# A change to a kernel

A Trainium2 kernel in Tile. Each change is traced through the code before it is run; then its result is given, and at the end why.

## The inputs

From the reference program:

~~~python
D_MODEL = 2048
BATCH = 1
SEQ = 256
DEPTH = 1
DEC_BATCH = 8
DEC_SEQ = 4
PAST_LEN = 2048
PAGE_SIZE = 128
G_RWKV = D_MODEL // 2
G_CONV = D_MODEL - G_RWKV
HEAD_SIZE = 64
N_HEADS = G_RWKV // HEAD_SIZE
CONV_GROUP = 64
N_CONV_GROUPS = G_CONV // CONV_GROUP
CONV_W = 3
D_FF = ((8 * D_MODEL // 3 + 255) // 256) * 256
LORA_DECAY = max(32, int(round(1.8 * D_MODEL ** 0.5 / 32)) * 32)
LORA_ICLR = max(32, int(round(1.8 * D_MODEL ** 0.5 / 32)) * 32)
LORA_MV = max(32, int(round(1.3 * D_MODEL ** 0.5 / 32)) * 32)
LORA_GATE = max(32, int(round(0.6 * D_MODEL ** 0.8 / 32)) * 32)
RMS_EPS = 1e-6
GN_EPS = 64e-5
kernel_name = 'hymba_rwkv7_shortconv_convffn_adaln_step'
~~~

The reference program's inputs, by name, type and shape:

~~~text
x_prompt: float32 [1, 256, 2048]
x_sample: float32 [8, 4, 2048]
c_prompt: float32 [1, 2048]
c_sample: float32 [8, 2048]
state_wkv: float32 [1, 8, 16, 64, 64]
state_shift: float32 [1, 8, 2048]
state_conv: float32 [1, 8, 2, 1024]
state_ffn: float32 [1, 8, 2, 11264]
ada_w: float32 [1, 2048, 12288]
ada_b: float32 [1, 12288]
norm_g: float32 [1, 2, 2048]
final_norm_g: float32 [2048]
w_in: float32 [1, 2048, 6144]
mu_x: float32 [1, 4, 2048]
mu_rkv: float32 [1, 3, 1024]
decay_w0: float32 [1, 1024]
decay_lora1: float32 [1, 2048, 96]
decay_lora2: float32 [1, 96, 1024]
iclr_a0: float32 [1, 1024]
iclr_lora1: float32 [1, 2048, 96]
iclr_lora2: float32 [1, 96, 1024]
gate_lora1: float32 [1, 2048, 256]
gate_lora2: float32 [1, 256, 1024]
vres_v0: float32 [0, 1024]
vres_lora1: float32 [0, 2048, 64]
vres_lora2: float32 [0, 64, 1024]
k_k: float32 [1, 1024]
k_a: float32 [1, 1024]
r_k: float32 [1, 16, 64]
ln_x_w: float32 [1, 1024]
ln_x_b: float32 [1, 1024]
conv_w: float32 [1, 3, 1024]
w_out: float32 [1, 2048, 2048]
ffn_up: float32 [1, 2048, 11264]
ffn_conv: float32 [1, 3, 11264]
ffn_down: float32 [1, 5632, 2048]
~~~

## The kernel

This version passes the check below. Parts that the changes do not touch are left out, as marked.

~~~python
from contextlib import ExitStack
import numpy as np
import concourse.bass as bass
import concourse.tile as tile
from concourse import mybir
from concourse._compat import with_exitstack
F32 = mybir.dt.float32
F32R = mybir.dt.float32r
AF = mybir.ActivationFunctionType
ALU = mybir.AluOpType
PSUM = bass.MemoryType.PSUM
P = 128
D = 2048
KT = D // P
G = 1024
F = 5632
NF = F // P
HS = 64
NP = G // P
T0 = 256
NB = 8
TS = 4
NT = T0 + NB * TS
NL = T0 + NB * (TS + 1)
LW = NL + 2
NC = T0 + 2 + NB * (TS + 2)
CL = 64
RMS_EPS = 1e-6
GN_EPS = 64e-5
DECAY = float(np.exp(-0.5))
SH1, SC1, GA1, SH2, SC2, GA2 = range(6)
_CONST_COLS = [('ident', 128), ('ones', 128), ('blk', 128), ('i2', 64), ('ctr', 128), ('map', 128), ('mas', 128),
               ('bm', 8), ('scan', 288)]
CO = {}
# ... lines 35 to 38 left out
NCONST = _off
def shape_constants():
    c = np.zeros((P, NCONST), np.float32)
    def put(name, a):
        o, w = CO[name]
        c[:, o:o + w] = a
# ... lines 45 to 64 left out
def kernel_body(ctx, tc, i, o):
    nc = tc.nc
    V, S, E, GP = nc.vector, nc.scalar, nc.tensor, nc.gpsimd
    MUL, ADD, SUB = ALU.mult, ALU.add, ALU.subtract
    def pool(name, bufs=1, space=None, **kw):
        return tc.tile_pool(name=name, bufs=bufs, reuse_waits="tile", **({'space': space} if space else {}), **kw)
# ... lines 71 to 74 left out
    def work_pools(nraw, products=True):
        st = ExitStack()
        cur['raw'] = st.enter_context(pool("rawp", nraw, side="right"))
        if products:
            cur['hl'] = st.enter_context(pool("hlp", 3, side="right"))
            cur['acc'] = st.enter_context(pool("accp", 3, PSUM))
            cur['wk'] = st.enter_context(pool("wkp", 4, PSUM))
        return st
    work = work_pools(5)
    con = cst.tile([P, NCONST], F32, name="con")
    def C(name):
        a, w = CO[name]
        return con[:, a:a + w]
    ident = C('ident')
    def bank(tag="wk"):
        return cur['wk'].tile([P, 512], F32, tag=tag, name=tag)
    def accbank():
        return cur['acc'].tile([P, 512], F32, tag="acc", name="acc")
    def adabank():
        return adap.tile([P, 512], F32, tag="ada", name="ada")
    def rawtile():
        return cur['raw'].tile([P, 2048], F32, tag="raw", name="raw")
    def ex(ap, n):
        return ap.rearrange("p (a z) -> p a z", z=1).broadcast_to([ap.shape[0], ap.shape[1], n])
    def exf(ap, n):
        return ap.rearrange("p (z a) -> p z a", z=1).broadcast_to([ap.shape[0], n, ap.shape[1]])
    def split(raw, k):
        n = raw.shape[2]
        hi = cur['hl'].tile([P, 1024], F32R, tag="whi", name="whi")[:, :k * n].rearrange("p (k n) -> p k n", n=n)
        lo = cur['hl'].tile([P, 1024], F32R, tag="wlo", name="wlo")[:, :k * n].rearrange("p (k n) -> p k n", n=n)
        S.copy(hi, raw)
        V.tensor_tensor(lo, raw, hi.bitcast(F32), SUB)
        return hi, lo
    def split_act(hi, lo, src):
        S.copy(hi, src)
        V.tensor_tensor(lo, src, hi.bitcast(F32), SUB)
    def mm3(acc, wh, wl, xh, xl, start, stop):
        E.matmul(acc, wh, xh, start=start, stop=False)
        E.matmul(acc, wh, xl, start=False, stop=False)
        E.matmul(acc, wl, xh, start=False, stop=stop)
    def load_piece(src, k0, nk, c0, ncol):
        raw = rawtile().rearrange("p (k n) -> p k n", k=nk)
        cur['ld'] = nc.sync.dma_start(raw, src[k0 * P:(k0 + nk) * P, c0:c0 + ncol].rearrange("(k p) n -> p k n", p=P))
        return raw
    actH = actp.tile([P, KT, NL], F32R, name="actH")
    actL = actp.tile([P, KT, NL], F32R, name="actL")
    vec = cst.tile([P, 552], F32, name="vec")
    cT = cst.tile([P, KT, 32], F32, name="cT")
    modT = cst.tile([P, 6, KT, 9], F32, name="modT")
    gmT = cst.tile([P, KT, 9], F32, name="gmT")
    shO = cst.tile([P, 9, KT], F32, name="shO")
    coO = cst.tile([P, 18, NP], F32, name="coO")
    omka = cst.tile([P, NP], F32, name="omka")
    actx = ctx.enter_context(ExitStack())
    Ap = actx.enter_context(pool("Ap"))
    A = Ap.tile([P, 24, LW], F32, name="A")
    gln = Ap.tile([P, 4, NT], F32R, name="l1h")
    glo = Ap.tile([P, 4, NT], F32R, name="l1l")
    setup = ExitStack()
    sp = setup.enter_context(pool("setup", side="right"))
    if True:
        rows = sp.tile([P, 7, P], F32, name="rows")
        V.memset(cT, 0.0)
        def ldrows(r0, slot, src, q=GP):
            n = src.shape[0]
            q.dma_start(rows[r0:r0 + n, slot, :], src)
# ... lines 141 to 145 left out
        nc.sync.dma_start(xs[1], i['x_prompt'][0, 128:256])
        nc.sync.dma_start(xs[2][:32], i['x_sample'].rearrange("b t d -> (b t) d"))
        ldrows(0, 0, i['norm_g'][0].rearrange("l (k x) -> (l k) x", x=P))
        ldrows(48, 0, i['mu_x'][0, 0:3].rearrange("l (k x) -> (l k) x", x=P))
        ldrows(0, 1, i['ada_b'][0].rearrange("(k x) -> k x", x=P))
        ldrows(32, 0, i['final_norm_g'].rearrange("(k x) -> k x", x=P))
        ldrows(0, 3, i['state_shift'][0].rearrange("b (k x) -> (b k) x", x=P))
        ldrows(0, 2, i['mu_rkv'][0].rearrange("l (k x) -> (l k) x", x=P))
        ldrows(24, 2, i['decay_w0'][0].rearrange("(k x) -> k x", x=P))
        ldrows(32, 2, i['iclr_a0'][0].rearrange("(k x) -> k x", x=P))
        ldrows(40, 2, i['k_k'][0].rearrange("(k x) -> k x", x=P))
        ldrows(48, 2, i['k_a'][0].rearrange("(k x) -> k x", x=P))
        ldrows(56, 2, i['r_k'][0].rearrange("(k h) x -> k (h x)", h=2))
        ldrows(64, 2, i['ln_x_w'][0].rearrange("(k x) -> k x", x=P))
        ldrows(72, 2, i['ln_x_b'][0].rearrange("(k x) -> k x", x=P))
        ldrows(80, 2, i['conv_w'][0].rearrange("l (k x) -> (l k) x", x=P))
        ldrows(0, 4, i['state_conv'][0].rearrange("b l (k x) -> (b l k) x", x=P))
        cs = sp.tile([P, 2, P], F32, name="cs")
        S.activation(cs[:, 0], rows[:, 5], AF.Silu)
        S.activation(cs[:16, 1], rows[:16, 6], AF.Silu)
        tc.keep_in_program_order(S.preload_act_table_set('natural_log_exp_and_others'))
        ps = bank()
        E.transpose(ps[:, 0:128], cs[:, 0], ident)
        E.transpose(ps[:, 128:144], cs[:16, 1], ident[:16, :16])
        V.tensor_copy(cT[:, :, 1:9], ps[:, 0:128].rearrange("p (b k) -> p k b", k=KT))
        V.tensor_copy(cT[:, :, 0], ps[:, 128:144])
    g1v, g2v, gfv = vec[:, 0:16], vec[:, 16:32], vec[:, 32:48]
    muxv = vec[:, 48:96]
    adabv = vec[:, 96:192]
    murkv = vec[:, 192:216]
    w0v, a0v, kkv, kav, rkv_, lnw, lnb = (vec[:, 216 + 8 * n:224 + 8 * n] for n in range(7))
    cwv = vec[:, 272:296]
    shT = vec[:, 296:424]
    coT = vec[:, 424:552]
    ada_sb = cst.tile([P, 512], F32, name="ada_sb")
    def ada_vector(m):
        ps = adabank()
        for k in range(KT):
            raw = rawtile()
            nc.sync.dma_start(raw, i['ada_w'][0, k * P:(k + 1) * P, m * D:(m + 1) * D])
            for g in range(4):
                E.matmul(ps[32 * g:32 * g + 32], cT[:, k, :], raw[:, 512 * g:512 * g + 512],
                         start=(k == 0), stop=(k == KT - 1))
            if k < KT - 1:
                yield
        S.copy(ada_sb, ps)
        pt = adabank()
        for j in range(4):
            E.transpose(pt[:, j * P:(j + 1) * P], ada_sb[:, j * P:(j + 1) * P], ident)
        ptv = pt.rearrange("p (j g c) -> p j g c", g=4, c=32)
        for j in range(4):
            V.tensor_tensor(modT[:, m].rearrange("p (g j) c -> p j g c", j=4)[:, j], ptv[:, j, :, 0:9],
                            ex(adabv[:, m * KT:(m + 1) * KT].rearrange("p (g j) -> p j g", j=4)[:, j], 9), ADD)
        yield
    def ada_block(ms, k0, nk):
        ps = adabank()
        nb = 2 * nk // 4
        for mb in range(nb):
            mg = ms if nb == 1 else ms[mb:mb + 1]
            kc = 16 // (len(mg) * nk)
            for q in range(KT // kc):
                raw = rawtile().rearrange("p (m k n) -> p m k n", m=len(mg), k=kc)
                for mi, m in enumerate(mg):
                    nc.sync.dma_start(raw[:, mi], i['ada_w'][0, q * kc * P:(q + 1) * kc * P,
                                                             m * D + k0 * P:m * D + (k0 + nk) * P]
                                      .rearrange("(k p) n -> p k n", p=P))
                for kk in range(kc):
                    k = kc * q + kk
                    for g in range(4):
                        E.matmul(ps[32 * g:32 * g + 32, mb * P:(mb + 1) * P], cT[:, k, :],
                                 raw[:, g // nk, kk, g % nk * P:(g % nk + 1) * P], start=(k == 0), stop=(k == KT - 1))
                if mb < nb - 1 or q < KT // kc - 1:
                    yield
        V.tensor_copy(ada_sb[:, :nb * P], ps[:, :nb * P])
        pt = adabank()
        for mb in range(nb):
            E.transpose(pt[:, mb * P:mb * P + P], ada_sb[:, mb * P:mb * P + P], ident)
        ptv = pt[:, 0:nb * P].rearrange("p (k c) -> p k c", c=32)
        for mi, m in enumerate(ms):
            V.tensor_tensor(modT[:, m, k0:k0 + nk, :], ptv[:, mi * nk:(mi + 1) * nk, 0:9],
                            ex(adabv[:, m * KT + k0:m * KT + k0 + nk], 9), ADD)
        yield
    def chain(gens):
        for g in gens:
            yield from g
    done = [0]
    def step(g):
        if g is rest:
            done[0] += 1
        next(g, None)
    def rest_until(n):
        while done[0] < n:
            step(rest)
    def drain(g):
        for _ in g:
            pass
    def rsqrt_col(q, w, n=1):
        v, r, t, u = (q[:w, n * c:n * c + n] for c in range(4))
        V.tensor_scalar(v, v, 1.0 / D, RMS_EPS, MUL, ADD)
        S.activation(r, v, AF.Ln)
        S.activation(r, r, AF.Exp, scale=-0.5)
        V.tensor_tensor(t, r, r, MUL)
        V.tensor_tensor(t, t, v, MUL)
        V.tensor_scalar(t, t, -0.5, 1.5, MUL, ADD)
        V.tensor_tensor(u, r, t, MUL)
    def rms_scale(pl, ps):
        v = pl.tile([P, NT], F32, tag="rms", name="rms_v", bufs=4)
        rs = pl.tile([P, NT], F32, tag="rms", name="rms_r", bufs=4)
        t = pl.tile([P, NT], F32, tag="rms", name="rms_t", bufs=4)
        V.tensor_scalar(v, ps[:, :NT], 1.0 / D, RMS_EPS, MUL, ADD)
        S.activation(t, v, AF.Ln)
        S.activation(rs, t, AF.Exp, scale=-0.5)
        V.tensor_tensor(t, rs, rs, MUL)
        V.tensor_tensor(t, t, v, MUL)
        V.tensor_scalar(t, t, -0.5, 1.5, MUL, ADD)
        V.tensor_tensor(rs, rs, t, MUL)
        return rs
    def samp5(ap):
        return ap.rearrange("p (b t) -> p b t", t=5)[:, :, 1:5]
    def s4(ap):
        return ap.rearrange("p (b t) -> p b t", t=4)
    def s6(ap):
        return ap.rearrange("p (b t) -> p b t", t=6)
    rest = chain([ada_vector(m) for m in (GA1, SC2, SH2, GA2)])
    dr = ctx.enter_context(pool("dr", 1, bass.MemoryType.DRAM))
    dX = dr.tile([P, KT, NT], F32, name="dX")
    with actx:
        w_in = i['w_in'][0]
        with pool("x1") as xp:
            xT = xp.tile([P, KT, NT], F32, name="xT")
            L1 = xp.tile([P, 4, NL], F32, name="L1")
            rs = xp.tile([P, NT], F32, name="rs")
            psr = accbank()
            m = xp.tile([P, 12], F32, name="m")
            V.memset(m[:, 2:3], 1.0)
            for n, (a, w) in enumerate(((0, 128), (128, 128), (256, 32))):
                S.activation(xT[:w, 8:].rearrange("p k t -> p (k t)")[:, :D], xs[n][:w], AF.Square,
                             accum_out=m[:w, n:n + 1])
            rsqrt_col(m, P, 3)
            for n, (a, w) in enumerate(((0, 128), (128, 128), (256, 32))):
                dg = xp.tile([P, P], F32, tag="dg", name="dg", bufs=3)
                V.tensor_scalar(dg[:w, :w], ident[:w, :w], m[:w, 9 + n:10 + n], None, MUL)
                E.matmul(psr[:, a:a + w], C('ones')[:w], dg[:w, :w], start=True, stop=True)
            S.copy(rs, psr[:, :NT])
            for k in range(KT):
                ps = bank()
                for n, (a, w) in enumerate(((0, 128), (128, 128), (256, 32))):
                    E.transpose(ps[:, a:a + w], xs[n][:w, k * P:(k + 1) * P], ident[:w, :w])
                if k > 9:
                    S.copy(xT[:, k], ps[:, :NT])
                else:
                    V.tensor_copy(xT[:, k], ps[:, :NT])
            def turn_rows(*slots):
                ps = bank()
                off = 0
                for slot in slots:
                    n, c = ((96, 0), (96, 96), (104, 192), (128, 296), (128, 424))[slot]
                    tr = E.transpose(ps[:, off:off + n], rows[:n, slot], ident[:n, :n])
                    if slot in (2, 4):
                        tc.keep_in_program_order(tr)
                    V.tensor_copy(vec[:, c:c + n], ps[:, off:off + n])
                    off += n
            turn_rows(0, 1, 3)
            GP.memset(A[:, :, 1:2], 0.0)
            def make_h(k0, nk):
                hs = []
                ks = slice(k0, k0 + nk)
                V.scalar_tensor_tensor(gmT[:, ks], modT[:, SC1, ks], 1.0, ex(g1v[:, ks], 9), ADD, MUL)
                for k in range(k0, k0 + nk):
                    xn = xp.tile([P, NT], F32, tag="e", name="xn", bufs=5)
                    V.tensor_tensor(xn, xT[:, k], rs, MUL)
                    hf = xp.tile([P, LW], F32, tag="hf", name="hf", bufs=6)
                    GP.memset(hf[:, 0:2], 0.0)
                    S.activation(hf[:, 2:258], xn[:, 0:256], AF.Identity, scale=gmT[:, k, 0:1],
                                 bias=modT[:, SH1, k, 0:1])
                    hsv = samp5(hf[:, 258:LW])
                    V.tensor_tensor(hsv, s4(xn[:, 256:NT]), ex(gmT[:, k, 1:9], 4), MUL)
                    V.tensor_tensor(hsv, hsv, ex(modT[:, SH1, k, 1:9], 4), ADD)
                    GP.tensor_copy(hf[:, 258:LW].rearrange("p (b t) -> p b t", t=5)[:, :, 0],
                                   shT.rearrange("p (b k) -> p b k", k=KT)[:, :, k])
                    split_act(actH[:, k], actL[:, k], hf[:, 2:LW])
                    GP.tensor_copy(shO[:, 0:1, k], hf[:, 257:258])
                    GP.tensor_copy(shO[:, 1:9, k], hf[:, 258:LW].rearrange("p (b t) -> p b t", t=5)[:, :, 4])
                    hs.append(hf)
                return hs
            def lora1_k(k, kk, nk, hf, wv, ps):
                xx = xp.tile([P, NL], F32, tag="xe", name="xx", bufs=4)
                V.tensor_tensor(xx, hf[:, 1:LW - 1], hf[:, 2:LW], SUB)
                wh, wl = wv
                for n, cols in enumerate(((0,), (1,), (2, 3))):
                    xi = xp.tile([P, NL], F32, tag="xe", name="xi", bufs=4)
                    V.scalar_tensor_tensor(xi, xx, muxv[:, n * KT + k:n * KT + k + 1], hf[:, 2:LW], MUL, ADD)
                    xh = xp.tile([P, NL], F32R, tag="xh", name="xh", bufs=3)
                    xl = xp.tile([P, NL], F32R, tag="xl", name="xl", bufs=3)
                    split_act(xh, xl, xi)
                    for cidx in cols:
                        a = (0, 96, 192, 320)[cidx]
                        w = 96 if cidx < 2 else 128
                        mm3(ps[cidx][:w, :NL], wh[:, kk % 2, a:a + w], wl[:, kk % 2, a:a + w], xh, xl,
                            kk == 0, kk == nk - 1)
            blocks = [(0, 2), (2, 2), (4, 4), (8, 4), (12, 4)]
            drain(ada_block([SC1, SH1], *blocks[0]))
            hn = make_h(*blocks[0])
            ada = chain([ada_block([SC1, SH1], *b) for b in blocks[1:]])
            plan = ((2, 2, 1), (4, 3, 0), (2, 2, 2, 2, 0, 0), (2, 2, 2, 2, 0, 0))
            count = 0
            for bi, (k0, nk) in enumerate(blocks):
                hs = hn
                last = bi == len(blocks) - 1
                width, part = 2048 // nk, 1024 // nk
                npc = 3 * G // width
                for nb in range(npc):
                    raw = load_piece(w_in, k0, nk, nb * width, width)
                    for ct in range(width // P):
                        cw = ct * P % part
                        if cw == 0:
                            hv, lv = split(raw[:, :, ct * P:ct * P + part], nk)
                        cw = slice(cw, cw + P)
                        acc = accbank()
                        for kk in range(nk):
                            mm3(acc[:, :NL], hv[:, kk, cw], lv[:, kk, cw],
                                actH[:, k0 + kk], actL[:, k0 + kk], kk == 0, kk == nk - 1)
                        t = nb * width // P + ct
                        if bi == 0:
                            S.copy(A[:, t, 2:LW], acc[:, :NL])
                        else:
                            V.tensor_tensor(A[:, t, 2:LW], acc[:, :NL], A[:, t, 2:LW], ADD)
                    if bi == 0 and nb == 0:
                        nc.sync.dma_start(con[:, 2 * P:], i['consts'][:, 2 * P:])
                        turn_rows(2, 4)
                        V.tensor_scalar(omka, kav, -1.0, 1.0, MUL, ADD)
                        setup.close()
                    for _ in range(0 if last else plan[bi][nb]):
                        step(ada)
                        count += 1
                        if count == 2 * (k0 + nk - blocks[0][1] + blocks[bi + 1][1]):
                            hn = make_h(*blocks[bi + 1])
                    if last and nb == 2:
                        with tc.issue_after(cur['ld'].ins):
                            nc.sync.dma_start(dX, xT)
                    if nb == 0:
                        raw = rawtile()
                        rw = raw[:, :nk * 448].rearrange("p (k n) -> p k n", k=nk)
                        for name, a, w in (('decay_lora1', 0, 96), ('iclr_lora1', 96, 96), ('gate_lora1', 192, 256)):
                            nc.sync.dma_start(rw[:, :, a:a + w], i[name][0][k0 * P:(k0 + nk) * P]
                                              .rearrange("(k p) n -> p k n", p=P))
                        lps = [bank() for _ in range(4)]
                        for kk in range(nk):
                            if kk % 2 == 0:
                                lwv = split(rw[:, kk:kk + 2], 2)
                            lora1_k(k0 + kk, kk, nk, hs[kk], lwv, lps)
                        for cidx in range(4):
                            w = 96 if cidx < 2 else 128
                            if bi == 0:
                                S.copy(L1[:w, cidx], lps[cidx][:w, :NL])
                            else:
                                V.tensor_tensor(L1[:w, cidx], lps[cidx][:w, :NL], L1[:w, cidx], ADD)
            def compact(dst, src, func):
                S.activation(dst[:, 0:T0], src[:, 0:T0], func)
                S.activation(s4(dst[:, T0:NT]), samp5(src[:, T0:NL]), func)
            for cidx, func in ((0, AF.Tanh), (1, AF.Copy), (2, AF.Sigmoid), (3, AF.Sigmoid)):
                w = 96 if cidx < 2 else P
                f = xp.tile([P, NT], F32, tag="e", name="l1f", bufs=5)
                compact(f[:w], L1[:w, cidx], func)
                split_act(gln[:w, cidx], glo[:w, cidx], f[:w])
        work.close()
        work = work_pools(4)
        Bp = actx.enter_context(pool("Bp"))
        XA = Bp.tile([P, NP, NT], F32, name="XA")
        XB = Bp.tile([P, NP, NT], F32, name="XB")
        pend = Bp.tile([P, NP, 12], F32, name="pend")
        dN = dr.tile([NP, 4, P, CL], F32, name="dN")
        dNs = dr.tile([2, NP, 32, TS], F32, name="dNs")
        dT = dr.tile([2, 32, 32, 32], F32, name="dT")
        dTT = dr.tile([2, 2, 32, 32, 32], F32, name="dTT")
        dTs = dr.tile([2, NP, 32, TS], F32, name="dTs")
        LO, HI = slice(0, CL), slice(CL, P)
        half = (LO, HI)
        i2 = C('i2')
        def v5(ap):
            return ap.rearrange("p (c t) -> p c t", t=CL)
        def slot(n, p):
            return A[:, n * NP + p, 2:2 + NT]
        with pool("tm1") as wp:
            ocv = wp.tile([P, NP, NT], F32, name="ocv")
            UL = wp.tile([P, 32, 32], F32, name="UL")
            ULs = wp.tile([P, TS, TS], F32, name="ULs")
            TL = wp.tile([P, 32, 32], F32, name="TL")
            TTL = wp.tile([P, 32, 32], F32, name="TTL")
            TTs = wp.tile([P, TS, TS], F32, name="TTs")
            def e_tile(name):
                return wp.tile([P, NT], F32, tag="e", name=name, bufs=8)
            def lerp(n, p):
                t = n * NP + p
                d = wp.tile([P, NL], F32, tag="ld", name="ld", bufs=2)
                V.tensor_tensor(d, A[:, t, 1:LW - 1], A[:, t, 2:LW], SUB)
                mu = murkv[:, t:t + 1]
                V.scalar_tensor_tensor(A[:, t, 2:2 + T0], d[:, 0:T0], mu, A[:, t, 2:2 + T0], MUL, ADD)
                d2 = wp.tile([P, NB * TS], F32, tag="ld2", name="ld2", bufs=2)
                V.scalar_tensor_tensor(s4(d2), samp5(d[:, T0:NL]), mu, samp5(A[:, t, 2 + T0:LW]), MUL, ADD)
                GP.tensor_copy(A[:, t, 2 + T0:2 + NT], d2)
            def lora2():
                raw = rawtile().rearrange("p (n x) -> p n x", n=2)
                for n, name in enumerate(('decay_lora2', 'iclr_lora2')):
                    nc.sync.dma_start(raw[:96, n], i[name][0])
                for n, dst, b in ((0, XA, w0v), (1, XB, a0v)):
                    hi = cur['hl'].tile([P, 1024], F32R, tag="whi", name="whi")
                    lo = cur['hl'].tile([P, 1024], F32R, tag="wlo", name="wlo")
                    split_act(hi[:96], lo[:96], raw[:96, n])
                    for p in range(NP):
                        ps = bank()
                        c = slice(p * P, (p + 1) * P)
                        mm3(ps[:, :NT], hi[:96, c], lo[:96, c], gln[:96, n], glo[:96, n], True, True)
                        S.activation(dst[:, p], ps[:, :NT], AF.Sigmoid, bias=b[:, p:p + 1])
            def first(p):
                sg, a = XA[:, p], XB[:, p]
                r, k = slot(0, p), slot(1, p)
                kk = e_tile("kk")
                S.activation(kk, k, AF.Square, scale=kkv[:, p:p + 1])
                ps = bank()
                E.matmul(ps[:, :NT], C('blk'), kk, start=True, stop=True)
                rn = e_tile("rn")
                V.tensor_scalar(rn, ps[:, :NT], 1e-24, None, ALU.max)
                r0 = e_tile("r0")
                S.activation(r0, rn, AF.Ln)
                S.activation(r0, r0, AF.Exp, scale=-0.5)
                V.tensor_tensor(rn, rn, r0, MUL)
                V.tensor_tensor(rn, rn, r0, MUL)
                V.tensor_scalar(rn, rn, -0.5, 1.5, MUL, ADD)
                V.tensor_tensor(rn, rn, r0, MUL)
                cs_, cx, pin, ipv = e_tile("cs"), e_tile("cx"), e_tile("pin"), e_tile("ipv")
                V.tensor_tensor_scan(cs_, C('scan'), sg, 0.0, MUL, ADD)
                V.tensor_tensor(cx, cs_, sg, SUB)
                S.activation(pin, cs_, AF.Exp, scale=-DECAY)
                S.activation(ipv, cs_, AF.Exp, scale=DECAY)
                S.activation(cx, cx, AF.Exp, scale=-DECAY)
                V.scalar_tensor_tensor(kk, k, kkv[:, p:p + 1], rn, MUL, MUL)
                V.scalar_tensor_tensor(XA[:, p], kk, -1.0, cx, MUL, MUL)
                V.tensor_tensor(kk, kk, a, MUL)
                V.tensor_scalar(a, a, kav[:, p:p + 1], omka[:, p:p + 1], MUL, ADD)
                V.tensor_tensor(k, k, a, MUL)
                V.tensor_tensor(XB[:, p], kk, ipv, MUL)
                V.tensor_tensor(k, k, ipv, MUL)
                V.tensor_tensor(r, r, pin, MUL)
                GP.tensor_copy(pend[:, p, 0:4], v5(pin[:, :T0])[:, :, CL - 1])
                GP.tensor_copy(pend[:, p, 4:12], s4(pin[:, T0:])[:, :, TS - 1])
                nt = wp.tile([P, 4, CL], F32, tag="nt", name="nt", bufs=2)
                ns = wp.tile([P, NB, TS], F32, tag="ns", name="ns", bufs=2)
                nr = wp.tile([P, TS], F32, tag="nr", name="nr", bufs=2)
                for h in range(2):
                    H = half[h]
                    ps = bank()
                    for c in range(4):
                        cc = slice(c * CL, (c + 1) * CL)
                        E.matmul(ps[H, cc], XB[H, p, cc], XA[H, p, cc], start=True, stop=True)
                    S32 = slice(h * CL, h * CL + 32)
                    E.matmul(ps[S32, 256:288], XB[H, p, T0:], XA[H, p, T0:], start=True, stop=True)
                    S.copy(nt[H], v5(ps[H, :256]))
                    V.tensor_tensor(ns[S32], s4(ps[S32, 256:288]), ex(C('bm')[S32], TS), MUL)
                    V.tensor_reduce(nr[S32], ns[S32].rearrange("p b t -> p t b"), mybir.AxisListType.X, ADD)
                    nc.sync.dma_start(dNs[h, p], nr[S32])
                nc.sync.dma_start(dN[p].rearrange("c s t -> s c t"), nt)
            def substitute():
                for h in range(2):
                    nc.sync.dma_start(ULs[h * CL:(h + 1) * CL].rearrange("u a b -> u (a b)"),
                                      dNs[h].rearrange("p (b s) t -> (p b) (s t)", s=TS))
                for q in range(2):
                    for h in range(2):
                        u, x = q * CL + h * 32, h * CL + q * 32
                        nc.sync.dma_start(UL[u:u + 32], dN[:, :, x:x + 32, 32 * q:32 * q + 32]
                                          .rearrange("p c s t -> (p c) s t"))
                for n, U, W in ((TS, ULs, wp.tile([P, TS, TS], F32, name="TLs")), (32, UL, TL)):
                    GP.memset(W, 0.0)
                    GP.memset(W.rearrange("p a b -> p (a b)")[:, ::n + 1], 1.0)
                    for s in range(n - 1):
                        m = n - 1 - s
                        t = wp.tile([P, 256], F32, tag="st", name="st", bufs=2)
                        tv = t[:, :m * (s + 1)].rearrange("p (a b) -> p a b", b=s + 1)
                        V.tensor_tensor(tv, ex(U[:, s, s + 1:n], s + 1), exf(W[:, s, 0:s + 1], m), MUL)
                        V.tensor_tensor(W[:, s + 1:n, 0:s + 1], W[:, s + 1:n, 0:s + 1], tv, ADD)
                    S.copy(TTs if n == TS else TTL, W.rearrange("p a b -> p b a"))
                nc.sync.dma_start(dTs.rearrange("h p (b s) t -> (h p b) (s t)", s=TS), TTs.rearrange("u a b -> u (a b)"))
                nc.sync.dma_start(dT.rearrange("h u t s -> (h u) (t s)"), TL[:CL].rearrange("u a b -> u (a b)"))
                nc.sync.dma_start(dTT.rearrange("q h u s t -> (q h u) (s t)"), TTL.rearrange("u a b -> u (a b)"))
            def conv():
                for jj in range(4):
                    cg = wp.tile([P, 2, NL], F32, tag="cg", name="cg")
                    z = [wp.tile([P, NC], F32, tag="z", name="z", bufs=2) for _ in range(2)]
                    for part, c0 in enumerate((4096, 5120, 3072)):
                        accs = [accbank(), accbank()]
                        for q in range(2):
                            raw = load_piece(w_in, 8 * q, 8, c0 + 256 * jj, 256)
                            for kk in range(8):
                                k = 8 * q + kk
                                if kk % 4 == 0:
                                    hv, lv = split(raw[:, kk:kk + 4], 4)
                                for n in range(2):
                                    cw = slice(n * P, (n + 1) * P)
                                    mm3(accs[n][:, :NL], hv[:, kk % 4, cw], lv[:, kk % 4, cw],
                                        actH[:, k], actL[:, k], k == 0, k == KT - 1)
                            if q == 0:
                                yield
                        for n in range(2):
                            conv_evac(part, 2 * jj + n, accs[n], cg[:, n], z[n])
                        yield
            def conv_evac(part, j, acc, cg, z):
                if part == 0:
                    S.copy(cg, acc[:, :NL])
                elif part == 1:
                    zb = wp.tile([P, NC], F32, tag="zb", name="zb", bufs=1)
                    GP.memset(zb[:, 0:2], 0.0)
                    GP.tensor_copy(s6(zb[:, 258:NC])[:, :, 0:2],
                                   coT.rearrange("p (b t k) -> p b t k", t=2, k=NP)[:, :, :, j])
                    V.tensor_tensor(zb[:, 2:258], acc[:, :T0], cg[:, :T0], MUL)
                    V.tensor_tensor(s6(zb[:, 258:NC])[:, :, 2:6], samp5(acc[:, T0:NL]), samp5(cg[:, T0:NL]), MUL)
                    GP.tensor_copy(coO[:, 0:2, j], zb[:, 256:258])
                    GP.tensor_copy(coO[:, 2:18, j].rearrange("p (b t) -> p b t", t=2), s6(zb[:, 258:NC])[:, :, 4:6])
                    V.tensor_scalar(z[:, :NC - 2], zb[:, 0:NC - 2], cwv[:, j:j + 1], None, MUL)
                    for t in (1, 2):
                        V.scalar_tensor_tensor(z[:, :NC - 2], zb[:, t:NC - 2 + t], cwv[:, 8 * t + j:8 * t + j + 1],
                                               z[:, :NC - 2], MUL, ADD)
                else:
                    V.tensor_tensor(ocv[:, j, 0:T0], acc[:, :T0], z[:, :T0], MUL)
                    V.tensor_tensor(s4(ocv[:, j, T0:NT]), samp5(acc[:, T0:NL]), s6(z[:, 258:NC])[:, :, 0:4], MUL)
            cv = conv()
            lora2()
            tc.keep_in_program_order(S.preload_act_table_set('natural_log_exp_and_others'))
            for p in range(NP):
                for n in range(3):
                    lerp(n, p)
                first(p)
                step(cv)
                step(cv)
                for _ in range(2):
                    step(rest)
            substitute()
            drain(cv)
            for j in range(NP):
                split_act(actH[:, NP + j, :NT], actL[:, NP + j, :NT], ocv[:, j])
        work.close()
        work = work_pools(3, False)
        with pool("tm2", 2) as wp, pool("tmp", 1, PSUM) as pp:
            cur['wk'] = pp
            BUFS = {'fr': 3, 'so': 2, 'tl': 2}
            def bk(tag):
                return pp.tile([P, 512], F32, tag=tag, name=tag, bufs=BUFS[tag])
            def twice(shape, name):
                return [wp.tile(shape, F32, name=f"{name}{n}", bufs=1) for n in range(2)]
            TTb = twice([P, 5, P], "TTb")
            MTb = twice([P, 3, P], "MTb")
            Cb = twice([P, 4, P], "Cb")
            ARb = twice([P, NB, 2, 2, TS], "ARbd")
            RYb = twice([CL, 2, 2, CL], "RYs")
            for t in TTb + MTb + Cb + ARb + RYb:
                GP.memset(t, 0.0)
            T1 = wp.tile([P, NP * 4, 32], F32, name="T1", bufs=1)
            TTc = wp.tile([P, NP * 4, 32], F32, name="TTc", bufs=1)
            tc_ = wp.tile([P, NP, TS], F32, name="tc", bufs=1)
            for h in range(2):
                S32 = slice(h * CL, h * CL + 32)
                nc.sync.dma_start(T1[S32], dT[h].rearrange("u t s -> t u s"))
                nc.sync.dma_start(tc_[S32], dTs[h].rearrange("p s t -> s p t"))
                for q in range(2):
                    B32 = slice(h * CL + 32 * q, h * CL + 32 * q + 32)
                    nc.sync.dma_start(TTc[B32], dTT[q, h].rearrange("u s t -> s u t"))
            def loads(p):
                if p >= NP:
                    return None
                s0r = wp.tile([P, NB // 2, P], F32, tag="s0r", name="s0r")
                for h in range(2):
                    for b2 in range(2):
                        nc.sync.dma_start(s0r[half[b2], :, half[h]],
                                          i['state_wkv'][0, b2::2, 2 * p + h].rearrange("b i j -> i b j"))
                return s0r
            def second(p, s0r):
                TTbd, MTbd, Cbd, ARbd, RYs = (t[p % 2] for t in (TTb, MTb, Cb, ARb, RYb))
                w2 = wp.tile([P, 2, P], F32, tag="w2", name="w2", bufs=1)
                GP.dma_start(w2, i['gate_lora2'][0, :, p * P:(p + 1) * P].rearrange("(k p) n -> p k n", p=P))
                for h in range(2):
                    S32 = slice(h * CL, h * CL + 32)
                    V.tensor_tensor(s4(TTbd[S32, 4, S32]), exf(tc_[S32, p], NB), ex(C('bm')[S32], TS), MUL)
                    for q in range(2):
                        B32 = slice(h * CL + 32 * q, h * CL + 32 * q + 32)
                        GP.tensor_copy(TTbd[B32, 0:4, B32], TTc[B32, 4 * p:4 * p + 4])
                AR = wp.tile([P, 2, 5 * CL], F32, tag="AR", name="AR")
                BK = wp.tile([P, 5, 3 * CL], F32, tag="BK", name="BK", bufs=2)
                BKh = wp.tile([P, 3 * CL], F32, tag="BKh", name="BKh", bufs=1)
                vp = wp.tile([P, 448], F32, tag="vp", name="vp", bufs=1)
                GP.memset(vp[:, 0:CL], 0.0)
                GP.memset(vp[:, CL + NT:448], 0.0)
                GP.memset(AR[:, :, NT:5 * CL], 0.0)
                GP.memset(BK[:, 4].rearrange("p (z t) -> p z t", t=CL)[:, :, 32:CL], 0.0)
                GP.memset(BKh.rearrange("p (z t) -> p z t", t=CL)[:, :, 32:CL], 0.0)
                r, k, xa, xb = slot(0, p), slot(1, p), XA[:, p], XB[:, p]
                S.copy(AR[:, 0, :NT], xa)
                S.copy(AR[:, 1, :NT], r)
                V.tensor_copy(vp[:, CL:CL + NT], slot(2, p))
                for z, src in ((0, xb), (1, k)):
                    S.copy(BK[:, 0:4, z * CL:(z + 1) * CL], v5(src[:, :T0]))
                    S.copy(BK[:, 4, z * CL:z * CL + 32], src[:, T0:])
                V.tensor_copy(BK[:, :, 2 * CL:3 * CL], BK[:, :, 0:CL])
                p4 = pend[:, p, 4:12]
                for z, src in ((0, xb), (1, k)):
                    V.tensor_tensor(s4(BKh[:, z * CL:z * CL + 32]), s4(src[:, T0:]), ex(p4, TS), MUL)
                V.tensor_copy(BKh[:, 2 * CL:2 * CL + 32], BKh[:, 0:32])
                for h in range(2):
                    for y in range(2):
                        GP.tensor_copy(ARbd[half[h], :, h, y], s4(AR[half[h], y, T0:NT]))
                bon = xa
                V.scalar_tensor_tensor(bon, r, rkv_[:, p:p + 1], k, MUL, MUL)
                W, S4 = r[:, 0:3 * CL].rearrange("p (c t) -> p c t", t=CL), r[:, 0:P]
                RR = xb[:, 0:3 * CL].rearrange("p (c t) -> p c t", t=CL)
                X4, R = r[:, 3 * CL:4 * CL], xb[:, 3 * CL:4 * CL]
                Z = k[:, 0:P].rearrange("p (c t) -> p c t", t=32)
                St = [None, Cbd[:, 0], k[:, 0:P], k[:, P:2 * P], S4]
                AM = wp.tile([P, 2, 5, P], F32, tag="AM", name="AM")
                AX = wp.tile([P, 4, 2, CL], F32, tag="AX", name="AX", bufs=1)
                BKt = wp.tile([P, 2, 5, CL], F32, tag="BKt", name="BKt")
                UV = wp.tile([P, 2, 5, CL], F32, tag="UV", name="UV")
                for h in range(2):
                    H = half[h]
                    psA, psS = bk("fr"), bk("fr")
                    for c in range(5):
                        cc = slice(c * CL, (c + 1) * CL)
                        E.matmul(psA[:, c * P:(c + 1) * P] if c < 4 else psS[:, 0:P], BK[H, c, h * CL:h * CL + P],
                                 AR[H, :, cc], start=True, stop=True)
                    V.tensor_tensor(AM[:, h, 0:4], psA.rearrange("p (c t) -> p c t", t=P), exf(C('map'), 4), MUL)
                    V.tensor_tensor(AM[:, h, 4], psS[:, 0:P], C('mas'), MUL)
                for h in range(2):
                    pt = bk("fr")
                    for c in range(4):
                        E.transpose(pt[:, c * CL:(c + 1) * CL], BK[half[h], c, h * CL:h * CL + P],
                                    ident[half[h], half[h]])
                    E.transpose(pt[:, 256:320], BKh[half[h], h * CL:h * CL + P], ident[half[h], half[h]])
                    S.copy(BKt[:, h], v5(pt[:, 0:320]))
                for h in range(2):
                    pt = bk("fr")
                    for c in range(5):
                        E.transpose(pt[:, c * CL:(c + 1) * CL], vp[half[h], (c + h) * CL:(c + h) * CL + P],
                                    ident[half[h], half[h]])
                    S.copy(UV[half[1 - h], h], v5(pt[half[1 - h], 0:320]))
                for h in range(2):
                    q0, q1 = slice(h * CL, h * CL + 32), slice(h * CL + 32, (h + 1) * CL)
                    ps = bk("fr")
# ... lines 690 to 714 left out
                S0T = wp.tile([P, NB, CL], F32, tag="S0T", name="S0T", bufs=1)
                S.copy(S0T, ps.rearrange("p (b i) -> p b i", i=CL))
                S0w = wp.tile([P, NB, CL], F32, tag="S0w", name="S0w", bufs=1)
# ... lines 718 to 739 left out
                for h in range(2):
                    H = half[h]
                    V.tensor_tensor(Cbd[H, :, H], v5(ps[H, 0:256]), ex(pend[H, p, 0:4], CL), MUL)
                for h in range(2):
                    H = half[h]
# ... lines 745 to 764 left out
                for c in range(5):
                    cc = slice(c * CL, (c + 1) * CL)
                    for h in range(2):
                        H = half[h]
# ... lines 769 to 775 left out
                sp_ = wp.tile([P, CL], F32, tag="sp", name="sp", bufs=1)
# ... lines 777 to 780 left out
                for h in range(2):
                    UVe = wp.tile([P, NB, CL], F32, tag="UVe", name="UVe", bufs=1)
# ... lines 783 to 785 left out
                so = wp.tile([P, NB // 2, P], F32, tag="so", name="so", bufs=1)
# ... lines 787 to 815 left out
                w2h = wp.tile([P, 2, P], F32R, tag="w2h", name="w2h", bufs=1)
                w2l = wp.tile([P, 2, P], F32R, tag="w2l", name="w2l", bufs=1)
# ... lines 818 to 830 left out
    with ExitStack() as fctx:
# ... lines 832 to 834 left out
        xT = fp.tile([P, KT, NT], F32, name="xT2")
        cw = fp.tile([P, 3, 2 * NF], F32, name="cw")
        sF = fp.tile([P, 2 * NB, 2 * NF], F32, name="sF")
        uO = fp.tile([P, 2 + 2 * NB, 2 * NF], F32, name="uO")
        def f_tile(name, w=NT):
            return fp.tile([P, w], F32, tag="f", name=name, bufs=6)
        for k in range(0, KT, 4):
            GP.dma_start(xT[:, k:k + 4], dX[:, k:k + 4])
        def taps():
            for c0, src, dst in ((0, i['ffn_conv'][0], cw), (0, i['state_ffn'][0].rearrange("b t f -> (b t) f"), sF)):
                n = src.shape[0]
                raw = rawtile()[:, :n * P].rearrange("p (r x) -> p r x", x=P)
                nc.sync.dma_start(raw[:2 * NF], src.rearrange("r (j x) -> j r x", x=P))
                for r0 in range(0, n, 4):
                    m = min(4, n - r0)
                    ps = bank()
                    for r in range(m):
                        E.transpose(ps[:, r * 2 * NF:(r + 1) * 2 * NF], raw[:2 * NF, r0 + r], ident[:2 * NF, :2 * NF])
                    S.copy(dst[:, r0:r0 + m], ps[:, :m * 2 * NF].rearrange("p (r j) -> p r j", r=m))
        def residual(t, acc, m):
            V.scalar_tensor_tensor(xT[:, t, :T0], acc[:, :T0], modT[:, m, t, 0:1], xT[:, t, :T0], MUL, ADD)
            d = fp.tile([P, NB * TS], F32, tag="rd", name="rd", bufs=2)
            V.tensor_tensor(s4(d), s4(acc[:, T0:NT]), ex(modT[:, m, t, 1:9], TS), MUL)
            V.tensor_tensor(xT[:, t, T0:], xT[:, t, T0:], d, ADD)
        def sumsq(dst, t, eng=V):
            if t == 0:
                S.activation(dst, xT[:, t], AF.Square)
            else:
                q = f_tile("q")
                S.activation(q, xT[:, t], AF.Square)
                eng.tensor_tensor(dst, dst, q, ADD)
# ... lines 866 to 878 left out
        ssq = fp.tile([P, NT], F32, name="ssq2")
# ... lines 880 to 884 left out
            def ev(n, acc):
                t = 2 * c2 + n
                residual(t, acc, GA1)
                sumsq(ssq, t)
# ... lines 889 to 906 left out
        def filt(j, acc):
            b = fp.tile([P, NC], F32, tag="ub", name="ub", bufs=2)
# ... lines 909 to 915 left out
            z = fp.tile([P, NC], F32, tag="uz", name="uz", bufs=5)
# ... lines 917 to 920 left out
        def up(g):
            gH = fp.tile([P, 4, NT], F32R, tag="gH", name="gH", bufs=2)
            gL = fp.tile([P, 4, NT], F32R, tag="gL", name="gL", bufs=2)
            for j2 in (4 * g, 4 * g + 2):
                za = {}
                def ev_a(n, acc):
                    z = filt(j2 + n, acc)
                    S.activation(z[:, :NC - 2], z[:, :NC - 2], AF.Silu)
                    za[n] = z
                def ev_b(n, acc):
                    z = filt(NF + j2 + n, acc)
                    gt = f_tile("gt")
                    GP.tensor_tensor(gt[:, :T0], z[:, :T0], za[n][:, :T0], MUL)
                    GP.tensor_tensor(s4(gt[:, T0:]), s6(z[:, 258:NC])[:, :, 0:4], s6(za[n][:, 258:NC])[:, :, 0:4], MUL)
                    split_act(gH[:, j2 - 4 * g + n], gL[:, j2 - 4 * g + n], gt)
# ... lines 936 to 962 left out
        def finish(t):
            sumsq(ssq, t, GP)
            q = f_tile("fq")
            V.tensor_scalar(q, xT[:, t], gfv[:, t:t + 1], None, MUL)
            ps = bank()
            for a, w in ((0, 128), (128, 128), (256, 32)):
                E.transpose(ps[:w, a // 128 * P:a // 128 * P + P], q[:, a:a + w], ident)
            S.copy(yo[0][:, :, t * P:(t + 1) * P], ps[:, 0:2 * P].rearrange("p (n x) -> p n x", x=P))
            S.copy(yo[1][:32, t * P:(t + 1) * P], ps[:32, 2 * P:3 * P])
        def turn_rows_out(src, m, n, dst):
            ps = bank()
            for c in range(m):
                E.transpose(ps[:n, c * P:(c + 1) * P], src[:, c], ident)
            r = fp.tile([P, 4, P], F32, tag="tq", name="tq", bufs=2)
            S.copy(r[:n, 0:m], ps[:n, 0:m * P].rearrange("p (c x) -> p c x", x=P))
            nc.sync.dma_start(dst.rearrange("(c n) x -> n c x", n=n), r[:n, 0:m])
        def turn_out(src, n, dst):
            ps = bank()
            E.transpose(ps[:n, :P], src, ident)
            r = fp.tile([P, P], F32, tag="to", name="to", bufs=3)
            S.copy(r[:n], ps[:n, :P])
            GP.dma_start(dst, r[:n])
# ... lines 985 to 990 left out
        NG = NF // 4
        gs = up(0)
        for g in range(NG):
# ... lines 994 to 996 left out
            if g == NG - 1:
                yo += [fp.tile([P, 2, D], F32, name="yoP"), fp.tile([32, D], F32, name="yoS")]
# ... lines 999 to 1002 left out
        q = fp.tile([P, 12], F32, name="fr")
# ... lines 1004 to 1016 left out
_INS = ['x_prompt', 'x_sample', 'c_prompt', 'c_sample', 'state_wkv', 'state_shift', 'state_conv', 'state_ffn',
# ... lines 1018 to 1020 left out
_OUTS = [('y_prompt', (1, T0, D)), ('y_sample', (NB, TS, D)), ('wkv_p', (1, 1, 16, HS, HS)), ('shift_p', (1, 1, D)),
         ('conv_p', (1, 1, 2, G)), ('ffn_p', (1, 1, 2, 2 * F)), ('wkv_s', (1, NB, 16, HS, HS)), ('shift_s', (1, NB, D)),
         ('conv_s', (1, NB, 2, G)), ('ffn_s', (1, NB, 2, 2 * F))]
def kernel(**inputs):
# ... lines 1025 to 1030 left out
    for name, a in given.items():
        arrays[f"in_{name}_dram"] = a
        i[name] = nc.dram_tensor(f"in_{name}_dram", a.shape, mybir.dt.from_np(a.dtype), kind="ExternalInput").ap()
    for name, shape in _OUTS:
        o[name] = nc.dram_tensor(f"out_{name}_dram", shape, F32, kind="ExternalOutput").ap()
# ... lines 1036 to 1040 left out
~~~

## The check

Each version is built for the chip and then run in the instruction-level simulator with its race detector on. The run must end, and the outputs must be finite and agree with the reference within bounds. A version can fail by a data race, a semaphore race, a deadlock, NaN or inf, wrong values, a read of memory that it has not written, or a refusal by the build. The simulator fills memory that was never written with NaN and refuses most reads of bytes that still belong to an earlier tile. Tile gives a tile its slot at its first write; tiles of one tag take their slots in the order in which the code first writes them, while other ready work may be reordered; a deadlock over slots is found when the kernel is built.

## Change 1, to the kernel above

~~~diff
--- before.py
+++ after.py
@@ -343,11 +343,11 @@
                         w = 96 if cidx < 2 else 128
                         mm3(ps[cidx][:w, :NL], wh[:, kk % 2, a:a + w], wl[:, kk % 2, a:a + w], xh, xl,
                             kk == 0, kk == nk - 1)
-            blocks = [(0, 2), (2, 2), (4, 4), (8, 4), (12, 4)]
+            blocks = [(0, 2), (2, 2), (4, 2), (6, 2), (8, 4), (12, 4)]
             drain(ada_block([SC1, SH1], *blocks[0]))
             hn = make_h(*blocks[0])
             ada = chain([ada_block([SC1, SH1], *b) for b in blocks[1:]])
-            plan = ((2, 2, 1), (4, 3, 0), (2, 2, 2, 2, 0, 0), (2, 2, 2, 2, 0, 0))
+            plan = ((2, 2, 1), (2, 2, 1), (2, 2, 1), (3, 2, 0), (3, 3, 1, 0, 0, 0))
             count = 0
             for bi, (k0, nk) in enumerate(blocks):
                 hs = hn
~~~

### Trace

1. Hunk one, first line: `blocks` changes from five entries to six. (4, 4) becomes (4, 2) and (6, 2), which touches the `ada_block` shapes, the `make_h` ranges, `load_piece` widths, tag "hf" (bufs=6) and the lora banks `lps`. Second line: `plan` goes from four rows to five and sets how many `step(ada)` calls follow each piece. `count` and the `make_h` trigger depend on both.

2. Number of steps in one `ada_block`. For nk = 2, `nb = 2 * nk // 4` is 1, `mg` has two entries and `kc = 16 // (2 * 2)` is 4, so q runs 0..3. There are three inner yields and a final one, 4 in total. For nk = 4, nb = 2, one m per group and kc = 4 give four yields for mb = 0, three for mb = 1 and the final one, 8 in total. Blocks 1..5 therefore need 4 + 4 + 4 + 8 + 8 = 28 steps.

3. Shapes of the new (4, 2) and (6, 2) blocks. `width, part = 2048 // nk, 1024 // nk` gives 1024 and 512, and `npc` is 3. A plan row of three entries matches. The raw view is [P, 2, 1024] and `split` takes 2 * 512 = 1024 columns, the whole of whi. The lora view needs 2 * 448 = 896 columns of 2048. `split(rw[:, kk:kk + 2], 2)` also takes 896 of 1024. These close on the tile sizes. The nk = 4 blocks have width 512 and npc = 6, and plan row 4 has six entries, so no index leaves `plan`; the last block takes 0 through `0 if last`.

4. Does the trigger `if count == 2 * (k0 + nk - blocks[0][1] + blocks[bi + 1][1])` fire in each block?
   - bi 0: threshold 2 * (2 - 2 + 2) = 4. Row (2, 2, 1) gives counts 1..5; 4 comes at nb = 1, and make_h(2, 2) runs.
   - bi 1: threshold 2 * (4 - 2 + 2) = 8. Counts 6..10; 8 comes at nb = 1, and make_h(4, 2) runs.
   - bi 2: threshold 2 * (6 - 2 + 2) = 12. Counts 11..15; 12 comes at nb = 0, and make_h(6, 2) runs.
   - bi 3: threshold 2 * (8 - 2 + 4) = 20. Row (3, 2, 0) gives counts 16..20; 20 comes at nb = 1, and make_h(8, 4) runs.
   - bi 4: threshold 2 * (12 - 2 + 4) = 28. Row (3, 3, 1, 0, 0, 0) gives counts 21..27. The value 28 is never reached.

   Resolved against the old rows: 5 + 7 + 8 + 8 = 28, with the last threshold also 28. The new rows sum to 5 + 5 + 5 + 5 + 7 = 27, one short.

5. At bi 2 the trigger now fires at nb = 0, before that block's `lora1_k`. Could "hf" deadlock? Two tiles of the current block and two of the next are live, four of six slots. At bi 3 two old and four new make six, and the two had their last read in nb = 0, before the trigger at nb = 1. This closes on `bufs=6`.

6. Consequence of the missing trigger. At bi = 5, `hs = hn` still names the four hf tiles of (8, 4), since `hn = make_h(*blocks[bi + 1])` did not run. The list has four entries, so `hs[kk]` raises no index error; `lora1_k(k0 + kk, ...)` would mix those tiles with the mux columns 12..15, giving wrong sums on its own. No later hf allocation has taken their slots.

7. Who writes actH and actL for k = 12..15? The writer is `split_act(actH[:, k], actL[:, k], hf[:, 2:LW])` in `make_h`. The other printed writer, `split_act(actH[:, NP + j, :NT], ...)`, stands after `drain(cv)`, far later. For the last block, `mm3(acc[:, :NL], ..., actH[:, k0 + kk], actL[:, k0 + kk], ...)` reads rows 12..15 at nb = 0. Those bytes have had no printed write. The xs lines are partly left out and do not supply a hidden-state write under these names.

8. Further effects: `conv()` also reads actH[:, k] for k up to 15, and shO columns 12..15 are never filled by `GP.tensor_copy(shO...)`. The last generator stays suspended before its final reduction, so modT[:, SC1, 12:16] and SH1 likewise stay unwritten. None of these precedes the matmul of step 7.

9. Forecast. The one-step shortfall is a build-time count and certain on every schedule. The first bad access is TensorE reading actH and actL rows 12..15, never written. With NaN-filled memory the same fault would next show as NaN; the stale hf values rank behind. The forecast is a failure by a read of unwritten memory, with NaN as the nearest alternative name.

Verdict before the run: it reads memory that it has not written, or goes out of bounds (chance of passing: 2 in 100).

### Result

The version read memory that it had not written, or went out of bounds.

~~~text
RuntimeError: Attempt to read data for sbuf tensor actH_77 (id: 7) accessed memory that's uninitialized
~~~

## Trying a fix

Steps 4 and 7 found this fault: `actH_77` is the `actH` tile, read uninitialized in rows 12..15 because the last row of `plan` stops `count` at 27. A repair must supply the 28th `step(ada)` inside block (8, 4), keeping the six blocks.

~~~diff
--- before.py
+++ after.py
@@ -348,5 +348,5 @@
             hn = make_h(*blocks[0])
             ada = chain([ada_block([SC1, SH1], *b) for b in blocks[1:]])
-            plan = ((2, 2, 1), (2, 2, 1), (2, 2, 1), (3, 2, 0), (3, 3, 1, 0, 0, 0))
+            plan = ((2, 2, 1), (2, 2, 1), (2, 2, 1), (3, 2, 0), (3, 3, 2, 0, 0, 0))
             count = 0
             for bi, (k0, nk) in enumerate(blocks):
~~~

The rows now sum to 5 + 5 + 5 + 5 + 8 = 28, so `make_h(12, 4)` runs at nb = 2 of block (8, 4), right after the final `ada_block` writes `modT`. Its four "hf" tiles reuse slots whose last `lora1_k` reads stand at nb = 0 of that block or earlier. No tile grows. The remaining risk is a schedule or pool effect in left-out lines, such as those of `adap`; it weighs little. Chance of passing: 93 in 100.

The patched version passed the check.

The run confirms that one more `step(ada)` is enough and that the fault hid no second one that the check finds; the patched version was not run on a chip. The patch cures the fault: `make_h(12, 4)` now runs before the last block reads its rows. All six blocks stay, and it gives up no part of the change. By the code, the missing step could also go into a zero entry of that `plan` row; this was not run.

## Why change 1 failed

The deciding rule comes from the loop's equality test: `make_h` for the next block runs only at the moment when `count` equals that block's threshold, and nothing later makes up for a missed match. The check's refusal of unwritten reads then exposes the gap. Before the change, the sum of the `plan` rows equalled the last threshold, which protected the `mm3` read.

A chip would be harmed too (not run): nothing printed puts the activations into those rows before they are multiplied, so the sums would use whatever SBUF held.

The trace in hindsight. The forecast was right. Steps 2, 4 and 7 decided it, and their counts hold when recounted. Step 7 leaned on left-out lines when it said that the xs code supplies no hidden-state write; the message settles that `actH` had unwritten bytes. The further faults in steps 6 and 8 (stale `hs`, unfilled `shO`, the suspended last generator) come from the same missing step, and by the code the patched version has none of them.

To carry over. When a change re-cuts a block list whose next stage starts on an exact equality of a running count, add up the schedule row by row and check that each block's threshold is among the counts that its own row produces. A threshold missed by even one step skips the producer silently while its consumer still runs.
